# A change to a kernel

A Trainium2 kernel in Tile. Each change is traced through the code before it is run; then its result is given, and at the end why.

## The inputs

From the reference program:

~~~python
D_MODEL = 1024
BATCH = 1
SEQ = 2048
DEPTH = 1
DEC_BATCH = 1
DEC_SEQ = 32
PAST_LEN = 256
CHUNK = 64
BAND_CHUNKS = 8
A_WINDOW = BAND_CHUNKS * CHUNK
N_HEADS_A = 8
HEAD_DIM_A = 64
WIDTH_A = N_HEADS_A * HEAD_DIM_A
REL_CLIP = 256
N_HEADS_B = 4
KEY_DIM_B = 64
VAL_DIM_B = 128
WIDTH_BK = N_HEADS_B * KEY_DIM_B
WIDTH_BV = N_HEADS_B * VAL_DIM_B
GATE_RANK = 16
GATE_TAU = 16.0
GLA_BLOCK = 16
N_MEM = 256
N_HEADS_MEM = 4
HEAD_DIM_MEM = D_MODEL // N_HEADS_MEM
D_FF = -(-(8 * D_MODEL) // (3 * 256)) * 256
MIX_WIDTH = WIDTH_A + WIDTH_BV
IN_SIZES = (WIDTH_A, WIDTH_A, WIDTH_A, WIDTH_BK, WIDTH_BK, WIDTH_BV, GATE_RANK, WIDTH_BV)
IN_OFFSETS = tuple(int(v) for v in np.cumsum(IN_SIZES)[:-1])
IN_WIDTH = sum(IN_SIZES)
EPS = 1e-6
kernel_name = "hybrid_chunkband_gla_stream_step"
_drawn_inputs = setup_inputs
def setup_inputs(seed: int = 0) -> dict:
    key = jax.random.key(seed)
    ks = iter(jax.random.split(key, 40))
    nrm = lambda shape, scale: jax.random.normal(next(ks), shape, jnp.float32) * scale
    gain = lambda shape: 1.0 + nrm(shape, 0.05)
    a_keep = min(A_WINDOW, PAST_LEN)
    L = DEPTH
    return {
        "x_prompt": nrm((BATCH, SEQ, D_MODEL), 1.0),
        "x_sample": nrm((DEC_BATCH, DEC_SEQ, D_MODEL), 1.0),
        "mem_prompt": nrm((BATCH, N_MEM, D_MODEL), 1.0),
        "cache_a_k": nrm((L, DEC_BATCH, a_keep, N_HEADS_A, HEAD_DIM_A), 1.0),
        "cache_a_v": nrm((L, DEC_BATCH, a_keep, N_HEADS_A, HEAD_DIM_A), 1.0),
        "state_gla": nrm((L, DEC_BATCH, N_HEADS_B, KEY_DIM_B, VAL_DIM_B), 1.0),
        "cache_mem_k": nrm((L, DEC_BATCH, N_MEM, N_HEADS_MEM, HEAD_DIM_MEM), 1.0),
        "cache_mem_v": nrm((L, DEC_BATCH, N_MEM, N_HEADS_MEM, HEAD_DIM_MEM), 1.0),
        "g_pre_mix": gain((L, D_MODEL)),
        "w_in": nrm((L, D_MODEL, IN_WIDTH), D_MODEL ** -0.5),
        "rel_bias": nrm((L, N_HEADS_A, 2 * REL_CLIP + 1), 0.2),
        "w_alpha2": nrm((L, GATE_RANK, WIDTH_BK), GATE_RANK ** -0.5),
        "b_alpha": nrm((L, WIDTH_BK), 0.1),
        "g_gla_out": gain((L, WIDTH_BV)),
        "w_o": nrm((L, MIX_WIDTH, D_MODEL), MIX_WIDTH ** -0.5),
        "g_post_mix": gain((L, D_MODEL)),
        "g_pre_mem": gain((L, D_MODEL)),
        "g_mem": gain((L, D_MODEL)),
        "w_mq": nrm((L, D_MODEL, D_MODEL), D_MODEL ** -0.5),
        "w_mk": nrm((L, D_MODEL, D_MODEL), D_MODEL ** -0.5),
        "w_mv": nrm((L, D_MODEL, D_MODEL), D_MODEL ** -0.5),
        "w_mo": nrm((L, D_MODEL, D_MODEL), D_MODEL ** -0.5),
        "g_post_mem": gain((L, D_MODEL)),
        "g_pre_ffn": gain((L, D_MODEL)),
        "w_ffn_gate": nrm((L, D_MODEL, D_FF), D_MODEL ** -0.5),
        "w_ffn_up": nrm((L, D_MODEL, D_FF), D_MODEL ** -0.5),
        "w_ffn_down": nrm((L, D_FF, D_MODEL), D_FF ** -0.5),
        "g_post_ffn": gain((L, D_MODEL)),
    }
def setup_inputs(seed=0):
    import zlib
    import numpy as np
    out = dict(_drawn_inputs(seed))
    spreads = {}
    factors = {}
    for name, (base, spread) in spreads.items():
        noise = np.random.default_rng([zlib.crc32(name.encode()), seed]).standard_normal(out[name].shape)
        drawn = base * np.exp(spread * noise) if base else spread * noise
        out[name] = __import__('jax').numpy.asarray(drawn.astype(out[name].dtype))
    for name, factor in factors.items():
        out[name] = (out[name] * factor).astype(out[name].dtype)
    return out
~~~

## The kernel

This version passes the check below. Parts that the changes do not touch are left out, as marked.

~~~python
from contextlib import ExitStack
from functools import partial
import concourse.bass as bass
import concourse.tile as tile
from concourse import mybir
from concourse._compat import with_exitstack
F32 = mybir.dt.float32
F32R = mybir.dt.float32r
AF = mybir.ActivationFunctionType
ALU = mybir.AluOpType
AX = mybir.AxisListType
PSUM = bass.MemoryType.PSUM
DRAM = bass.MemoryType.DRAM
P = 128
D = 1024
KT = D // P
# ... lines 17 to 26 left out
def even_split(total, cap):
    n = -(-total // cap)
    base = (total // n) // 2 * 2
    out = [base] * n
    left = total - base * n
    i = 0
    while left > 0:
        out[i] += 2
        left -= 2
# ... lines 36 to 39 left out
        self.tc, self.eng, self.on, self.last = tc, eng, False, None
# ... lines 41 to 53 left out
def encoder_step(ctx, tc, ins, outs):
    nc = tc.nc
    ACT, DVE, POOL, SP = nc.scalar, nc.vector, nc.gpsimd, nc.sync
# ... lines 57 to 59 left out
    dpool = ctx.enter_context(tc.tile_pool(name="dpool", bufs=1, space=DRAM))
    RW = dict(reuse_waits="tile")
# ... lines 62 to 71 left out
    def load_gain(gname):
        gt = cpool.tile([P, KT], F32, name=gname)
# ... lines 74 to 77 left out
    def split(hi, lo, src, lo_eng=None):
        ACT.copy(hi, src)
        if lo_eng is None:
            flip[0] += 1
            lo_eng = lo_set[0][flip[0] % len(lo_set[0])]
        lo_eng.tensor_tensor(out=lo, in0=src, in1=hi.bitcast(F32), op=ALU.subtract)
    def rstd_of(pool, ps_ap, n, count, name, bufs=2):
# ... lines 85 to 88 left out
    def norm_fm(pool, pspool, xs, n, name, tag="dense", rbufs=2):
        acc = pool.tile([P, n], F32, tag="nacc", name=name + "_acc")
        for k in range(KT):
# ... lines 92 to 97 left out
        ps = pspool.tile([P, 512], F32, tag=tag, name=name + "_ps")
        PE.matmul(ps[:, :n], lhsT=ones, rhs=acc, start=True, stop=True)
        return rstd_of(pool, ps[:, :n], n, D, name + "_r", rbufs)
    def apply_split(pool, xs, g, r, n, dst, name):
        for k in range(KT):
# ... lines 103 to 105 left out
            split(hi, lo, hf, POOL)
    def w_piece(wp, src, name, lo_eng=None):
        kk, m = src.shape[1], src.shape[2]
        with tc.high_priority(offset=PRI):
            raw = wp.tile([P, 544], F32, tag="wraw", name=name + "_r")[:, : kk * m].rearrange("p (k m) -> p k m", k=kk)
            SP.dma_start(raw, src)
            w = wp.tile([P, 2, 544], F32R, tag="wsp", name=name + "_s")
            hi = w[:, 0, : kk * m].rearrange("p (k m) -> p k m", k=kk)
            lo = w[:, 1, : kk * m].rearrange("p (k m) -> p k m", k=kk)
            split(hi, lo, raw, lo_eng)
        return hi, lo
    def load_w(wp, src, c0, width, name, lo_eng=None):
        kk = 544 // max(width, 128)
        res = []
        for k0 in range(0, KT, kk):
# ... lines 121 to 124 left out
    def mm3(ps, parts, first=True, last=True, skip=False):
# ... lines 126 to 130 left out
    def weave(*lists, lead=1.0):
        todo = [((i + 0.5) / len(items) * (1.0 if li else lead), li, i, it) for li, items in enumerate(lists) for i, it in enumerate(items)]
        return [it for *_, it in sorted(todo, key=lambda x: x[:3])]
    PB = [(0, 256), (512, 384), (1280, 400)]
    PBLK = [(s, 2 * h) for s, h in PB]
    BLK = [(0, 512), (512, 512), (1024, 512), (1536, 544)]
    NB = len(BLK)
# ... lines 138 to 148 left out
    h1d = [dpool.tile([D, n], F32, name=f"h1d{b}") for b, (_, n) in enumerate(BLK)]
    mkd = dpool.tile([D, NMEM], F32, name="mkd")
    mvd = dpool.tile([NMEM, D], F32, name="mvd")
    CB = [(i * 416, 416) for i in range(5)]
# ... lines 153 to 164 left out
    HK = KT // 2
# ... lines 166 to 201 left out
    with ExitStack() as ph:
        def pool(name, bufs, **kw):
            return ph.enter_context(tc.tile_pool(name=name, bufs=bufs, **RW, **kw))
# ... lines 205 to 211 left out
        py = pool("ppy", 3, space=PSUM)
# ... lines 213 to 230 left out
                        rst["ps", c] = pt.tile([P, 512], F32, tag="pt", name=f"xn{b}_{c}")
# ... lines 232 to 264 left out
        def operands(b, raw):
            h = PB[b][1]
            ops, tail = [], None
            if b == len(PB) - 1:
                tail = kp.tile([P, 2, KT, 32], F32R, name="tail")
                for (kh, c), r in raw.items():
                    t = tail[:, :, kh * HK : kh * HK + HK, c * 16 : c * 16 + 16]
                    split(t[:, 0], t[:, 1], r[:, :, h - 16 : h], DVE)
            def put(v, eng):
                m_ = mps[len(ops)].tile([P, 2, HK, 400], F32R, tag="mov", name=f"mi{b}_{len(ops)}")
                split(m_[:, 0, :, :h], m_[:, 1, :, :h], v, eng)
                ops.append((m_[:, 0, :, :h], m_[:, 1, :, :h]))
# ... lines 277 to 279 left out
            return wp.tile([P, WCH], F32, tag="wraw", name=name, bufs=4)
        def wsplit(v, name):
            kk, m = v.shape[1], v.shape[2]
            w = wp.tile([P, 2, WCH // 2], F32R, tag="wsp", name=name)[:, :, : kk * m].rearrange("p e (k m) -> p e k m", k=kk)
            split(w[:, 0], w[:, 1], v)
# ... lines 285 to 295 left out
        def weights_tm(col, low, name, tail):
            W = 264 if low else 256
            ops, extra = [], []
            with tc.high_priority(offset=PRI):
                raws = []
                for kq in range(2):
                    raw = []
                    for kh in range(2):
                        r = wtile(f"{name}_r{kh}{kq}")[:, : 4 * W].rearrange("p (k a m) -> p k a m", k=2, a=2)
# ... lines 305 to 325 left out
            Y = py.tile([P, 512], F32, tag="py", name=name + "_Y")[:, :h]
            Z = py.tile([P, 512], F32, tag="py", name=name + "_Z")[:, :h]
# ... lines 328 to 342 left out
        def tm_unit(b, ops, tail, col, low, dst, name):
            s, h = PB[b]
            W = 264 if low else 256
            nt = h // P
            w, extra = weights_tm(col, low, name, tail is not None)
            st = [stage(f"{name}_st{c}")[:, : nt * 2 * W].rearrange("p (t a m) -> p t a m", t=nt, a=2) for c in range(2)]
            cp = [cpp.tile([P, 800], F32, tag="cp", name=f"{name}_c{i}")[:, : nt * W].rearrange("p (t m) -> p t m", t=nt) for i in range(3)]
            bank = lambda p_, tag, nm: [p_.tile([P, 512], F32, tag=tag, name=f"{name}_{nm}{t}")[:, :W] for t in range(nt)]
            def prod(ps, i, t, first):
                mm3(ps, [((ops[i][0][:, k, t * P : t * P + P], ops[i][1][:, k, t * P : t * P + P]), tuple(x[:, k % 2] for x in w[i][k // 2])) for k in range(HK)], first, True, not first)
            def tail_prod(ps, ww, kh):
                mm3(ps[:32, :W], [((tail[:, 0, kh * HK + k], tail[:, 1, kh * HK + k]), tuple(x[:, k % 2] for x in ww[k // 2])) for k in range(HK)], kh == 0, True, kh == 1)
# ... lines 355 to 401 left out
            if tail is not None:
                sl = cpp.tile([P, 800], F32, tag="cp", name=name + "_tail")[:32, : 2 * W].rearrange("p (a m) -> p a m", a=2)
                for a in range(2):
                    ACT.copy(sl[:, a], T[a][:32, :W])
# ... lines 406 to 426 left out
        def keys(b, ops, u):
# ... lines 428 to 431 left out
            for a in range(2):
                c = 2 * u + a
                split(hi[:, a], lo[:, a], st[:, a])
# ... lines 435 to 467 left out
        def bias_head(h):
            fl = fls.pop(h)
            nb = fl[:, 640:1280]
            for j in range(2):
                ps = pt.tile([P, 512], F32, tag="pt", name=f"flp{h}_{j}")
                PE.matmul(ps[:, :320], lhsT=anti, rhs=fl[:, j * 320 : j * 320 + 320], start=True, stop=True)
                ACT.mul(nb[:, j * 320 : j * 320 + 320], ps[:, :320], -1.0)
            DVE.memset(nb[0:64, 576:640], BIG)
            DVE.memset(nb[64:128, 0:64], BIG)
            SP.dma_start(nbd[h], nb)
        items, raw = quarters(0, True)
        with tc.high_priority(offset=2 * PRI):
            for it in items:
                it()
        for b in range(len(PB)):
            ops, tail = operands(b, raw)
            units = [partial(tm_unit, b, ops, tail, 1024, True, vad[b], f"wva{b}")]
            units += [partial(queries, b, ops, u) for u in range(2)] + [partial(keys, b, ops, u) for u in range(2)]
            units += [partial(gla_qk, b, ops, 1536, qbd, 0.125, f"wqb{b}"), partial(gla_qk, b, ops, 1792, kbd, None, f"wkb{b}")]
            units += [partial(gates, b, ops, u) for u in range(2)]
            units += [partial(tm_unit, b, ops, tail, 2048, False, vbd[b], f"wvb{b}")]
            extra = []
            if b == 0:
                extra += [partial(load_gain, g) for g in ("g_post_mix", "g_pre_mem", "g_mem", "g_post_mem", "g_pre_ffn", "g_post_ffn")]
            if b == 1:
                extra += [bias_rows] + [f for h in range(HA) for f in (partial(bias_load, h), partial(bias_head, h))]
            if b + 1 < len(PB):
                items, raw = quarters(b + 1)
                extra += items
            for it in units[:1] + weave(units[1:-1], extra) + units[-1:]:
                it()
        SP.dma_start(outs["av_t"], vad[-1][256:])
    lo_set[0] = [POOL, DVE, POOL]
    wph = ctx.enter_context(ExitStack())
    wp = wph.enter_context(tc.tile_pool(name="wpool", bufs=4, **RW))
    with ExitStack() as ph:
        def pool(name, bufs, **kw):
            return ph.enter_context(tc.tile_pool(name=name, bufs=bufs, **RW, **kw))
        lp = pool("al", 2)
        kp = pool("ac", 1)
        up = pool("au", 4)
# ... lines 509 to 515 stand in the diff
        pm = pool("apm", 2, space=PSUM)
        pd = pool("apd", 1, space=PSUM)
        def xtile(name):
            return xp.tile([P, 1088], F32, tag="xw", name=name)
        rs = {}
        def stats(src, n, name):
            acc = kp.tile([P, 544], F32, tag="rs", name=name + "_r")[:, :n]
            rs[name] = acc
            def part(k):
                raw = sp.tile([P, 544], F32, tag="hr", name=f"{name}_x{k}")[:, :n]
                SP.dma_start(raw, src[k * P : (k + 1) * P, :])
                if k == 0:
                    ACT.activation(acc, raw, AF.Square)
                else:
                    sq = sp.tile([P, 544], F32, tag="st", name=f"{name}_sq{k}")[:, :n]
                    ACT.activation(sq, raw, AF.Square)
                    (POOL if k % 2 else DVE).tensor_tensor(out=acc, in0=acc, in1=sq, op=ALU.add)
                if k == KT - 1:
                    c0 = 0
                    for ci, cn in enumerate(even_split(n, 512)):
                        ps = pm.tile([P, 512], F32, tag="gla", name=f"{name}_n{ci}")
                        PE.matmul(ps[:, :cn], lhsT=ones, rhs=acc[:, c0 : c0 + cn], start=True, stop=True)
                        ACT.activation(acc[:, c0 : c0 + cn], ps[:, :cn], AF.Ln, bias=eps_t, scale=1.0 / D)
                        c0 += cn
                    ACT.activation(acc, acc, AF.Exp, scale=-0.5)
            return [partial(part, k) for k in range(KT)]
        def scaled(raw, src, k, g, r):
            SP.dma_start(raw, src[k * P : (k + 1) * P, :])
            if g is not None:
                DVE.scalar_tensor_tensor(out=raw, in0=raw, scalar=gains[g][:, k : k + 1], in1=r, op0=ALU.mult, op1=ALU.mult)
        def load_mov(src, n, name, order=range(KT), g=None, r=None):
            mv = {}
            for k in order:
                raw = sp.tile([P, 544], F32, tag="hr", name=f"{name}_r{k}")[:, :n]
                scaled(raw, src, k, g, r)
                m_ = mp.tile([P, 2, 544], F32R, tag="mov", name=f"{name}_{k}")
                split(m_[:, 0, :n], m_[:, 1, :n], raw)
                mv[k] = m_
            return mv
        def split_k(ks, kraw):
            for e in range(2):
                own, oth = slice(e * 64, e * 64 + 64), slice(64 - e * 64, 128 - e * 64)
                ACT.copy(ks[own, e], kraw[own])
                DVE.tensor_tensor(out=ks[oth, e], in0=kraw[own], in1=ks[own, e].bitcast(F32), op=ALU.subtract)
# ... lines 560 to 593 left out
        def load_q(t, n, c, name):
            (b, lo, hi, _), = pieces(PBLK, t, t + n)
            qd = lp.tile([P, 2, 256], F32R, tag="qd", name=name)
# ... lines 597 to 603 left out
        def scores(ps_out, qd, ql, ks, e, q0, nq, k0, ncol):
            for i, q in enumerate((qd, ql)):
                PE.matmul(ps_out, lhsT=q[:, e, q0 : q0 + nq], rhs=ks[:, e, k0 : k0 + ncol], start=i == 0, stop=i == 1)
# ... lines 607 to 625 left out
        def band_group(t0, c):
            tk0 = max(0, t0 - 4)
            g = {}
            def load():
                g["q"] = load_q(t0 * P, 256, c, f"q{t0}_{c}")
                ks = g["ks"] = lp.tile([P, 2, 768], F32R, tag="ks", name=f"ks{t0}_{c}")
                v = g["v"] = lp.tile([P, 6, P], F32, tag="v", name=f"v{t0}_{c}")
                for b, lo, hi, off in pieces(PBLK, tk0 * P, (t0 + 2) * P):
                    SP.dma_start(ks[:, :, off : off + hi - lo].bitcast(F32), kad[b][c][:, :, lo:hi])
                    SP.dma_start(v[:, off // P : (off + hi - lo) // P, :], vad[b][lo:hi, c * P : c * P + P].rearrange("(j p) d -> p j d", p=P))
                if t0 % 4 == 0:
                    nbs[c] = lp.tile([P, 2, 640], F32, tag="nb", name=f"nb{t0}_{c}")
                    SP.dma_start(nbs[c], nbd[2 * c : 2 * c + 2].rearrange("h p j -> p h j"))
                g["nb"] = nbs[c]
                g["osb"] = lp.tile([P, 256], F32, tag="osb", name=f"o{t0}_{c}", bufs=1)
            def unit(tt, e):
# ... lines 642 to 648 left out
                def first():
# ... lines 650 to 652 left out
                    for j in range(nh):
                        ps = pb.tile([P, 512], F32, tag="band", name=f"s{t}_{h}_{j}")
                        scores(ps[:, :w], *g["q"], g["ks"], e, tt * P, P, k0 + j * w, w)
                        halves.append(ps[:, :w])
                    u["pr"] = soft_unit(halves, g["nb"][:, e, 640 - ncol : 640], P, ncol, f"u{t}_{h}", POOL if e else DVE)
# ... lines 658 to 671 left out
        def band_sample(c):
# ... lines 673 to 675 left out
            def load():
                g["q"] = load_q(TP, TS, c, f"sq_{c}")
                ks = g["ks"] = lp.tile([P, 2, 768], F32R, tag="ks", name=f"sks_{c}")
                kc = up.tile([P, 640], F32, tag="sb", name=f"kc_{c}")[:, :NMEM]
                SP.dma_start(kc, ins["cache_k_t"][c * P : (c + 1) * P, :])
                split_k(ks[:, :, :NMEM], kc)
                SP.dma_start(ks[:, :, NMEM:NK].bitcast(F32), kad[bl][c][:, :, n0 : n0 + TS])
                v = g["v"] = lp.tile([P, 6, P], F32, tag="v", name=f"sv_{c}")
                SP.dma_start(v[:, 0:2, :], ins["cache_a_v"][0, 0].rearrange("(j p) h d -> p j (h d)", p=P)[:, :, c * P : (c + 1) * P])
                SP.dma_start(v[:TS, 2, :], vad[bl][n0 : n0 + TS, c * P : c * P + P])
                nb = g["nb"] = lp.tile([P, 2, 640], F32, tag="nb", name=f"snb_{c}")
                SP.dma_start(nb[:TS, :, :NK], nbd[2 * c : 2 * c + 2, :TS, 256 : 256 + NK].rearrange("h p j -> p h j"))
                g["osb"] = lp.tile([P, 256], F32, tag="osb", name=f"so_{c}", bufs=1)
            def unit(e):
                h = 2 * c + e
                u = {}
                def first():
                    ps = pb.tile([P, 512], F32, tag="band", name=f"ss_{h}")
                    scores(ps[:TS, :NK], *g["q"], g["ks"], e, 0, TS, 0, NK)
                    u["pr"] = soft_unit([ps[:TS, :NK]], g["nb"][:TS, e, :NK], TS, NK, f"su_{h}", DVE)
# ... lines 696 to 713 left out
        def gla_tile(tk, n, st, name):
            (b, lo, hi, _), = pieces(PBLK, tk, tk + n)
            ga = gp.tile([32, P], F32, tag="ga", name=name + "_ga", bufs=2)
            POOL.memset(ga, 1.0)
            SP.dma_start(ga[:16, :n], glow[b][:, lo:hi])
            kq = gp.tile([P, 2, 2, P], F32, tag="kq", name=name + "_kq", bufs=2)
# ... lines 720 to 722 left out
            v = gp.tile([P, 512], F32, tag="gv", name=name + "_v", bufs=2)
            SP.dma_start(v[:n], vbd[b][lo:hi])
            sg = gp.tile([P, 4, P], F32, tag="sg", name=name + "_sg", bufs=2)
# ... lines 726 to 730 left out
            la = gp.tile([P, 2, 256], F32, tag="la", name=name + "_la")
            laR = gp.tile([P, 2, 256], F32R, tag="laR", name=name + "_laR", bufs=2)
# ... lines 733 to 737 left out
            split(laR[:n, 0], laR[:n, 1], la[:n, 0], DVE)
# ... lines 739 to 742 left out
            for f in range(2):
                W = gp.tile([P, 9, P], F32, tag="W", name=f"{name}_W{f}", bufs=2)
                for i0, cnt in ((0, 4), (4, 4), (8, 1)) if n == P else ((0, 8),):
# ... lines 746 to 749 left out
                    ACT.activation(W[:, i0 : i0 + cnt, :n], ev, AF.Exp, scale=1.0 / 16.0)
                for l in range(l0, 8):
# ... lines 752 to 754 left out
                    wl = W[:, l, :n].rearrange("p (b s i) -> p s b i", s=2, i=h)
                    DVE.tensor_tensor(out=wl, in0=wl, in1=both, op=ALU.mult)
                cq = gp.tile([P, P], F32, tag="cq", name=f"{name}_cq{f}", bufs=2)
                POOL.tensor_tensor(out=cq[:, :n], in0=W[:, 0, :n], in1=kq[:, f, 1, :n], op=ALU.mult)
                POOL.tensor_tensor(out=W[:, i_suf, :n], in0=W[:, i_suf, :n], in1=kq[:, f, 0, :n], op=ALU.mult)
                Ws.append(W)
                cqs.append(cq)
                yield
            for f in range(2):
                W = Ws[f]
                for e in range(2):
# ... lines 766 to 768 left out
                    ms = gp.tile([P, 7, 64], F32, tag="ms", name=f"{name}_ms{h}")
                    sps = pm.tile([P, 8, 64], F32, tag="gla", name=f"{name}_s{h}")
                    at = at_p[h]
                    if n == P:
                        PE.matmul(sps[0:64, 7, :], lhsT=W[rs, 1, 0:64], rhs=W[rs, 1, 64:128], start=True, stop=True)
                        for li in range(7):
                            for bk in (slice(0, 64), slice(64, 128)):
                                lh, rh = (W[rs, 2 + li, bk], W[rs, 2 + li, bk]) if li < 6 else (kf[:, bk], qf[:, bk])
# ... lines 777 to 784 left out
                    else:
                        for li in range(6):
                            lh, rh = (W[rs, 3 + li, :n], W[rs, 3 + li, :n]) if li < 5 else (kf[:, :n], qf[:, :n])
# ... lines 788 to 794 left out
            kd = gp.tile([P, 2, P], F32, tag="kd", name=f"{name}_kd")
# ... lines 796 to 802 left out
            ob = gp.tile([P, 4, P], F32, tag="ob", name=name + "_ob")
            sm = gp.tile([P, 8], F32, tag="sm", name=name + "_sm")
# ... lines 805 to 821 left out
            for h in range(4):
                PE.transpose(tts[:, h, :n], ob[:n, h], ident[:n, :n])
            obT = gp.tile([P, 4, P], F32, tag="obT", name=name + "_obT")
            DVE.tensor_tensor(out=obT[:, :, :n], in0=tts[:, :, :n], in1=sg[:, :, :n], op=ALU.mult)
            SP.dma_start(od[b][512:1024, lo:hi].rearrange("(h p) n -> p h n", p=P), obT[:, :, :n])
        def states_out():
            for e in range(2):
                SP.dma_start(outs["gla_p"][0, 0].rearrange("(f e) d v -> e d f v", f=2)[e], state[e * 64 : e * 64 + 64, :, e, :])
                SP.dma_start(outs["gla_s"][0, 0].rearrange("(f e) d v -> e d f v", f=2)[e], state_s[e * 64 : e * 64 + 64, :, e, :])
        def mm3_steps(ps, parts, size=8):
            seq = [x for (lh, ll), (rh, rl) in parts for x in ((lh, rh), (lh, rl), (ll, rh))]
            for i, (a, b) in enumerate(seq):
                PE.matmul(ps, lhsT=a, rhs=b, start=i == 0, stop=i == len(seq) - 1)
                if i % size == size - 1 and i < len(seq) - 1:
                    yield
        def out_proj(b):
            s, n = BLK[b]
            chunks = even_split(n, 512)
            mv, y, ys, accs = {}, [], [], []
            order = (4, 5, 6, 7, 0, 1, 2, 3)
            def first():
                mv.update(load_mov(od[b], n, f"om{b}", order))
                y.extend(xtile(f"y1_{b}_{j}")[:, : 2 * n].rearrange("p (k n) -> p k n", k=2) for j in range(4))
                ys.extend(y[k // 2][:, k % 2] for k in range(KT))
                accs.append(xtile(f"acc1_{b}")[:, : 2 * n].rearrange("p (k n) -> p k n", k=2))
            def square(k, name):
                if k == 0:
                    ACT.activation(accs[0][:, 0], ys[0], AF.Square)
                else:
                    sq = sp.tile([P, 544], F32, tag="st", name=f"{name}_{b}_{k}")[:, :n]
                    ACT.activation(sq, ys[k], AF.Square)
                    DVE.tensor_tensor(out=accs[0][:, 0], in0=accs[0][:, 0], in1=sq, op=ALU.add)
            def rstd(name):
                acc, c0 = accs[0], 0
                for ci, cn in enumerate(chunks):
                    ps = pm.tile([P, 512], F32, tag="gla", name=f"{name}_{b}_ps{ci}")
                    PE.matmul(ps[:, :cn], lhsT=ones, rhs=acc[:, 0, c0 : c0 + cn], start=True, stop=True)
                    ACT.activation(acc[:, 1, c0 : c0 + cn], ps[:, :cn], AF.Ln, bias=eps_t, scale=1.0 / D)
                    c0 += cn
                ACT.activation(acc[:, 1], acc[:, 1], AF.Exp, scale=-0.5)
            def tile_m(m):
# ... lines 863 to 869 stand in the diff
                    if ci < len(chunks) - 1:
                        yield
                square(m, "sqa")
            def resid(j):
                acc = accs[0]
                for k in (2 * j, 2 * j + 1):
                    xr = sp.tile([P, 544], F32, tag="hr", name=f"x0r{b}_{k}")[:, :n]
                    SP.dma_start(xr, xt_in[k * P : (k + 1) * P, s : s + n])
                    DVE.scalar_tensor_tensor(out=ys[k], in0=ys[k], scalar=gains["g_post_mix"][:, k : k + 1], in1=acc[:, 1], op0=ALU.mult, op1=ALU.mult)
                    POOL.tensor_tensor(out=ys[k], in0=ys[k], in1=xr, op=ALU.add)
                    SP.dma_start(x1d[b][k * P : (k + 1) * P, :], ys[k])
                    square(k, "sqb")
            def scale(j):
                acc = accs[0]
                for k in (2 * j, 2 * j + 1):
                    DVE.scalar_tensor_tensor(out=ys[k], in0=ys[k], scalar=gains["g_pre_mem"][:, k : k + 1], in1=acc[:, 1], op0=ALU.mult, op1=ALU.mult)
                    SP.dma_start(h1d[b][k * P : (k + 1) * P, :], ys[k])
            fin = [partial(rstd, "sqa")] + [partial(resid, j) for j in range(4)] + [partial(rstd, "sqb")] + [partial(scale, j) for j in range(4)]
            return [first], [partial(tile_m, m) for m in range(KT)], fin
        def mem_kv():
            mv = []
            def first(tag):
                mv.clear()
                for k2 in range(KT // 2):
                    m_ = mp.tile([P, 2, 544], F32R, tag="mov", name=f"mm{tag}_{k2}")
                    for j in range(2):
                        raw = sp.tile([P, 544], F32, tag="hr", name=f"mm{tag}_r{k2}_{j}")[:, :NMEM]
                        scaled(raw, ins["mem_t"], 2 * k2 + j, "g_mem", rs["hm"])
                        v = m_[:, :, j * NMEM : (j + 1) * NMEM]
                        split(v[:, 0], v[:, 1], raw)
                        mv.append(v)
            def key(m):
                w = load_w(wp, ins["w_mk"][0], m * P, P, f"wmk{m}")
                ps = pd.tile([P, 512], F32, tag="dense", name=f"mkps{m}")
                yield from mm3_steps(ps[:, :NMEM], [(w[k], (mv[k][:, 0, :NMEM], mv[k][:, 1, :NMEM])) for k in range(KT)], 12)
                kf = sp.tile([P, 544], F32, tag="st", name=f"mkf{m}")
                DVE.tensor_copy(kf[:, :NMEM], ps[:, :NMEM])
                SP.dma_start(mkd[m * P : (m + 1) * P, :], kf[:, :NMEM])
                SP.dma_start(outs["mk_t"][m * P : (m + 1) * P, :], kf[:, :NMEM])
            def value(g4):
                w = load_w(wp, ins["w_mv"][0], g4 * 256, 256, f"wmv{g4}")
                for tt in range(2):
                    ps = pd.tile([P, 512], F32, tag="dense", name=f"mvps{g4}_{tt}")
                    yield from mm3_steps(ps[:, :256], [((mv[k][:, 0, tt * P : (tt + 1) * P], mv[k][:, 1, tt * P : (tt + 1) * P]), w[k]) for k in range(KT)], 12)
                    vf = sp.tile([P, 272], F32, tag="stt", name=f"mvf{g4}_{tt}")[:, :256]
                    DVE.tensor_copy(vf, ps[:, :256])
                    SP.dma_start(mvd[tt * P : (tt + 1) * P, g4 * 256 : (g4 + 1) * 256], vf)
                    SP.dma_start(outs["mem_v"][0, 0].rearrange("t h d -> t (h d)")[tt * P : (tt + 1) * P, g4 * 256 : (g4 + 1) * 256], vf)
                    if tt == 0:
                        yield
            return [partial(first, 0)] + [partial(key, m) for m in range(KT)], [partial(first, 1)] + [partial(value, g) for g in range(4)]
        def mem_q0():
# ... lines 922 to 931 stand in the diff
                SP.dma_start(qmd[0][m * P : (m + 1) * P, :], qf)
            return [first] + [partial(query, m) for m in range(KT)]
        gla_consts()
        for it in stats(ins["mem_t"], NMEM, "hm"):
            it()
        def steps(items):
            for it in items:
                r = it()
                if r is not None:
                    yield from r
                yield
        def take_steps(gen, n):
            for _ in range(n):
                next(gen, None)
        LAG = 2
        units, starts, loads = [], [], {}
        for b in range(NB):
            starts.append(len(units))
            t0 = BLK[b][0] // P
            groups = [band_group(t0 + 2 * (i % 2), i // 2) for i in range(8)]
            if b == NB - 1:
                for c in range(4):
                    groups.insert(2 + 3 * c, band_sample(c))
            for load, us in groups:
                loads[len(units)] = load
                units += us
        total = len(units)
        tiles = [gla_tile(t * P, P, state, f"g{t}") for t in range(TP // P)]
        tiles.insert(13, gla_tile(TP, TS, state_s, "gs"))
        next(tiles[0])
        order = []
        for i in range(len(tiles)):
            order += [i] * 7
            if i + 1 < len(tiles):
                order += [i + 1]
            order += [i] * 2
# ... lines 968 to 981 stand in the diff
                units[i][0]()
            if i >= LAG:
                units[i - LAG][1]()
            gen, n = dense[b]
            if off == 2 and b:
                take_steps(gen, 1)
            if off >= (5 if b > 1 else 3):
                k = -(-n // max(1, left))
                take_steps(gen, k)
                dense[b] = gen, n - k
            if i >= LAG:
                units[i - LAG][2]()
# ... lines 994 to 999 stand in the diff
                glad += 1
        for t in tiles:
            for _ in t:
                pass
        for gen, _ in dense:
# ... lines 1005 to 1014 stand in the diff
        hp = ph.enter_context(tc.tile_pool(name="bh", bufs=3, **RW))
        kv = ph.enter_context(tc.tile_pool(name="bkv", bufs=1, **RW))
        sp = ph.enter_context(tc.tile_pool(name="bs", bufs=2, **RW))
        mpa = ph.enter_context(tc.tile_pool(name="bma", bufs=6, **RW))
        mpb = ph.enter_context(tc.tile_pool(name="bmb", bufs=4, **RW))
        xp1 = ph.enter_context(tc.tile_pool(name="bx1", bufs=8, **RW))
        mp = ph.enter_context(tc.tile_pool(name="bmo", bufs=9, **RW))
        np_ = ph.enter_context(tc.tile_pool(name="bn", bufs=2, **RW))
        xps = [ph.enter_context(tc.tile_pool(name="bx0", bufs=8, **RW)), xp1]
        pd = ph.enter_context(tc.tile_pool(name="bpd", bufs=3, space=PSUM, **RW))
        pt = ph.enter_context(tc.tile_pool(name="bpt", bufs=1, space=PSUM, **RW))
        ps_ = ph.enter_context(tc.tile_pool(name="bps", bufs=2, space=PSUM, **RW))
        pv_ = ph.enter_context(tc.tile_pool(name="bpv", bufs=1, space=PSUM, **RW))
        pn = ph.enter_context(tc.tile_pool(name="bpn", bufs=1, space=PSUM, **RW))
        kTp = kv.tile([P, 2, KT, NMEM], F32R, name="kTp")
        vTp = kv.tile([P, 2, 2, D], F32R, name="vTp")
        def load_kv():
            for q in range(4):
                raw = sp.tile([P, 2, NMEM], F32, tag="kvr", name=f"kr{q}", bufs=3)
                SP.dma_start(raw, mkd[q * 256 : (q + 1) * 256, :].rearrange("(m p) n -> p m n", p=P))
                split(kTp[:, 0, 2 * q : 2 * q + 2], kTp[:, 1, 2 * q : 2 * q + 2], raw)
            for q in range(4):
                raw = sp.tile([P, 2, NMEM], F32, tag="kvr", name=f"vr{q}", bufs=3)
                SP.dma_start(raw, mvd[:, q * 256 : (q + 1) * 256].rearrange("(t p) n -> p t n", p=P))
                split(vTp[:, 0, :, q * 256 : (q + 1) * 256], vTp[:, 1, :, q * 256 : (q + 1) * 256], raw)
        def mem_h(b):
            s, n = CB[b]
            mv = []
            for k in range(KT):
                raw = hp.tile([P, 416], F32, tag="hr", name=f"h1_{b}_{k}")
                for bb, lo, hi, off in pieces(BLK, s, s + n):
                    SP.dma_start(raw[:, off : off + hi - lo], h1d[bb][k * P : (k + 1) * P, lo:hi])
                m_ = (mpa if k < 5 else mpb).tile([P, 2, 416], F32R, tag="mov", name=f"m2_{b}_{k}")
                split(m_[:, 0], m_[:, 1], raw)
                mv.append(m_)
            return mv
        def mem_q(b, mv, m):
            w = load_w(wp, ins["w_mq"][0], m * P, P, f"wmq{b}_{m}")
            ps = pd.tile([P, 512], F32, tag="dense", name=f"mqps{b}_{m}")
            mm3(ps[:, : CB[b][1]], [(w[k], (mv[k][:, 0], mv[k][:, 1])) for k in range(KT)])
            qo = sp.tile([P, 416], F32, tag="qo", name=f"qo{b}_{m}", bufs=1)
            ACT.mul(qo, ps[:, : CB[b][1]], 0.0625)
            SP.dma_start(qmd[b][m * P : (m + 1) * P, :], qo)
        def mem_attn(b):
# ... lines 1059 to 1065 left out
            def queries(h):
                q2 = []
                qfs = []
                for m in (2 * h, 2 * h + 1):
                    qf = sp.tile([P, 416], F32, tag="qf", name=f"qf{b}_{m}", bufs=3)
                    SP.dma_start(qf, qmd[b][m * P : (m + 1) * P, :])
                    q_ = sp.tile([P, 2, 416], F32R, tag="qsp", name=f"q2{b}_{m}", bufs=4)
                    split(q_[:, 0], q_[:, 1], qf, DVE)
# ... lines 1074 to 1076 left out
            def head(h, q2, qfs):
                if npr < n:
                    vs = sp.tile([P, 2, NMEM], F32, tag="kvr", name=f"vs{h}", bufs=3)
                    SP.dma_start(vs, ins["cache_mem_v"][0, 0].rearrange("(j p) h d -> p j h d", p=P)[:, :, h, :])
                    ksT = sp.tile([P, 2, NMEM], F32, tag="kvr", name=f"ksT{h}", bufs=3)
                    SP.dma_start(ksT, ins["cache_mk_t"][h * 256 : h * 256 + 256, :].rearrange("(j p) n -> p j n", p=P))
                prT = sp.tile([P, 2, 416], F32, tag="prT", name=f"prT{b}_{h}")
                for qi, (q0, nq, who) in enumerate(qt):
                    ps = ps_.tile([P, 512], F32, tag="sc", name=f"ms{b}_{h}_{qi}")
                    if who == "p":
                        mm3(ps[:nq, :NMEM], [((q2[j][:, 0, q0 : q0 + nq], q2[j][:, 1, q0 : q0 + nq]), (kTp[:, 0, 2 * h + j], kTp[:, 1, 2 * h + j])) for j in range(2)])
                    else:
                        for j in range(2):
                            PE.matmul(ps[:nq, :NMEM], lhsT=qfs[j][:, q0 : q0 + nq], rhs=ksT[:, j], start=j == 0, stop=j == 1)
                    st = sp.tile([P, 4], F32, tag="st4", name=f"mst{b}_{h}_{qi}", bufs=4)
                    DVE.tensor_reduce(out=st[:nq, 0:1], in_=ps[:nq, :NMEM], axis=AX.X, op=ALU.max, negate=True)
                    pr = sp.tile([P, NMEM], F32, tag="mpr", name=f"mpr{b}_{h}_{qi}", bufs=3)
# ... lines 1094 to 1099 left out
                    ACT.copy(prT[:, :, q0 : q0 + nq], pp[:, :2, :nq])
                prR = sp.tile([P, 2, 2, 416], F32R, tag="prR", name=f"prR{b}_{h}", bufs=1)
                split(prR[:, 0], prR[:, 1], prT, DVE)
                for j in range(2):
# ... lines 1104 to 1109 left out
                    m_ = ((mpa if len(mo) < 5 else mpb) if b == len(CB) - 1 else mp).tile([P, 2, 416], F32R, tag="mov", name=f"mo{b}_{h}_{j}")
                    ACT.copy(m_[:, 0], ps[:, :n])
                    DVE.tensor_tensor(out=m_[:, 1], in0=ps[:, :n], in1=m_[:, 0].bitcast(F32), op=ALU.subtract)
                    mo.append(m_)
            return mo, [lambda h=h: head(h, *queries(h)) for h in range(4)]
        def mem_out(b, mo):
            s, n = CB[b]
            y = []
            def tile_m(m):
                w = load_w(wp, ins["w_mo"][0], m * P, P, f"wmo{b}_{m}")
                ps = pd.tile([P, 512], F32, tag="dense", name=f"mops{b}_{m}")
                mm3(ps[:, :n], [(w[k], (mo[k][:, 0], mo[k][:, 1])) for k in range(KT)])
# ... lines 1122 to 1124 left out
            return [partial(tile_m, m) for m in range(KT)] + [partial(mem_fin, b, y)]
        def mem_fin(b, y):
            s, n = CB[b]
            last = b == len(CB) - 1
            with tc.high_priority(offset=2 * PRI if last else 0):
                r = norm_fm(np_, pn, y, n, f"n3_{b}")
                for k in range(KT):
                    xr = np_.tile([P, 416], F32, tag="xr", name=f"xr{b}_{k}")
                    for bb, lo, hi, off in pieces(BLK, s, s + n):
                        SP.dma_start(xr[:, off : off + hi - lo], x1d[bb][k * P : (k + 1) * P, lo:hi])
# ... lines 1135 to 1138 left out
                for k in range(KT):
# ... lines 1140 to 1142 left out
        mv = mem_h(1)
        out = []
        for b in range(len(CB)):
            mo, heads = mem_attn(b)
            fill = [partial(mem_q, b + 1, mv, m) for m in range(KT)] if b + 1 < len(CB) else out
            for it in weave(heads, fill, lead=QLEAD):
                it()
            if b + 2 < len(CB):
                mv = mem_h(b + 2)
            out = mem_out(b, mo)
            if b != len(CB) - 2:
                for it in out:
                    it()
# ... lines 1156 to 1158 left out
    with ExitStack() as ph:
        def pool(name, bufs):
            return ph.enter_context(tc.tile_pool(name=name, bufs=bufs, **RW))
        mps = {i: pool(f"cm{i}", 1) for i in (5, 6)}
        gp = pool("cg", 4)
        wp = pool("cw", 4)
        uu = pool("cu", UB)
        sp = pool("cs", 4)
        mps.update({i: pool(f"cm{i}", 1) for i in (4, 0, 1, 2, 3)})
# ... lines 1168 to 1170 left out
        pd = ph.enter_context(tc.tile_pool(name="cpd", bufs=6, space=PSUM, **RW))
        pt = ph.enter_context(tc.tile_pool(name="cpt", bufs=1, space=PSUM, **RW))
        pn = ph.enter_context(tc.tile_pool(name="cpn", bufs=1, space=PSUM, **RW))
        def stage(name):
            return gp.tile([P, HK, 348], F32, tag="stage", name=name)
        def ffn_raw(b):
            s, n = CF[b]
            raw = {}
            for kh, c in ((0, 0), (0, 1), (1, 1), (1, 0)):
                r = stage(f"hr{b}_{kh}{c}")
                for bb, lo, hi, off in pieces(CB, s + c * n, s + c * n + n):
                    SP.dma_start(r[:, :, off : off + hi - lo], h2d[bb][kh * 512 : kh * 512 + 512, lo:hi].rearrange("(k p) n -> p k n", p=P))
                raw[kh, c] = r[:, :, :n]
            return raw
        def ffn_ops(b, raw):
            n = CF[b][1]
            ops = []
            def put(src, eng):
                m_ = mps[len(ops)].tile([P, 2, HK, 348], F32R, tag="mov", name=f"mf{b}_{len(ops)}")
                split(m_[:, 0, :, :n], m_[:, 1, :, :n], src, eng)
                ops.append((m_[:, 0, :, :n], m_[:, 1, :, :n]))
            seven_mov(raw, put)
            return ops
        def unit_w(src, g, name):
            with tc.high_priority(offset=PRI):
                raw = []
                for kh in range(2):
                    r = wp.tile([P, HK, 2, P], F32, tag="wraw", name=f"{name}_r{kh}", bufs=WRB)
# ... lines 1199 to 1201 left out
                def put(q):
                    w = wp.tile([P, 2, HK, P], F32R, tag="wsp", name=f"{name}_s{len(ops)}", bufs=WSB)
                    split(w[:, 0], w[:, 1], raw[q])
# ... lines 1205 to 1211 left out
        def unit(w, m, n, name, dst):
            X, Y, Z = (pd.tile([P, 512], F32, tag="dense", name=f"{name}_{c}")[:, :n] for c in "XYZ")
            cp = [small(sp, "cp", f"{name}_c{i}", 4)[:, :n] for i in range(3)]
# ... lines 1215 to 1230 left out
        for b, (s, n) in enumerate(CF):
            ssqs, silu = {}, []
            acc = [xp.tile([P, KT, 348], F32, tag="acc", name=f"acc{b}_{ci}") for ci in range(2)]
            def gate_up(g, own=False):
                sg = {q: small(sp, "sg", f"sg{b}_{g}_{q[0]}{q[1]}", SGB)[:, :n] for q in QS}
# ... lines 1236 to 1240 left out
                u = [(gp if own else uu).tile([P, 2, 2, 348], F32R, tag="stage" if own else "u", name=f"u{b}_{g}_{j}") for j in range(2)]
                for q in QS:
                    DVE.tensor_tensor(out=sg[q], in0=sg[q], in1=up[q], op=ALU.mult)
                    ut = u[q[0]][:, :, q[1], :n]
                    split(ut[:, 0], ut[:, 1], sg[q], POOL)
                return u
            def down_w(f):
                row = []
                with tc.high_priority(offset=PRI):
                    raw_d = wp.tile([P, KT, P], F32, tag="wraw", name=f"wd{b}_{f}_r", bufs=WRB)
                    SP.dma_start(raw_d, ins["w_ffn_down"][0][f * P : (f + 1) * P, :].rearrange("p (k m) -> p k m", k=KT))
                    for q in range(2):
                        w = wp.tile([P, 2, HK, P], F32R, tag="wsp", name=f"wd{b}_{f}_{q}", bufs=WSB)
                        split(w[:, 0], w[:, 1], raw_d[:, q * HK : q * HK + HK])
                        row += [(w[:, 0, i], w[:, 1, i]) for i in range(HK)]
                return row
            def square(ci, m):
                if m == 0:
                    ssqs[ci] = small(np_, "nacc", f"ssq{b}_{ci}", 2)[:, :n]
                    ACT.activation(ssqs[ci], acc[ci][:, m, :n], AF.Square)
                else:
                    sq = small(np_, "nsq", f"sq{b}_{ci}_{m}", 1)[:, :n]
                    ACT.activation(sq, acc[ci][:, m, :n], AF.Square)
                    add(DVE, ssqs[ci], ssqs[ci], sq)
            def down(gs, us, cis=(1, 0), dn=None):
                dn = dn or [down_w(2 * g + j) for g in gs for j in range(2)]
                us = [ut for u in us for ut in u]
                for ci in cis:
                    for m in range(KT):
                        ps = pd.tile([P, 512], F32, tag="dense", name=f"pdn{b}_{gs[0]}_{m}_{ci}")
                        mm3(ps[:, :n], [(row[m], (ut[:, 0, ci, :n], ut[:, 1, ci, :n])) for row, ut in zip(dn, us)])
                        if gs[0] == 0:
                            DVE.tensor_copy(acc[ci][:, m, :n], ps[:, :n])
                        else:
                            add(DVE, acc[ci][:, m, :n], acc[ci][:, m, :n], ps[:, :n])
                        if gs[-1] == NF // 2 - 1:
                            square(ci, m)
                            if last and ci == 0:
                                ACT.mul(acc[ci][:, m, :n], acc[ci][:, m, :n], gains["g_post_ffn"][:, m : m + 1])
# ... lines 1280 to 1282 left out
            def load_x2(dst, kh, c0):
                for bb, lo, hi, off in pieces(CB, s + c0, s + c0 + n):
                    SP.dma_start(dst[:, :, off : off + hi - lo], x2d[bb][kh * 512 : kh * 512 + 512, lo:hi].rearrange("(k p) n -> p k n", p=P))
            def spare(i, name):
                return mps[i].tile([P, KT, 348], F32, tag="mov", name=name)
            def finish(ci, xrs):
                a = acc[ci]
                psn = pn.tile([P, 512], F32, tag="dense", name=f"n5_{b}_{ci}_ps")
                PE.matmul(psn[:, :n], lhsT=ones, rhs=ssqs[ci], start=True, stop=True)
                r = rstd_of(np_, psn[:, :n], n, D, f"n5_{b}_{ci}_r", 1)
                for kh in range(2):
                    xr = xrs(kh)
                    load_x2(xr, kh, ci * n)
# ... lines 1296 to 1299 left out
                    c0 = s + ci * n - (TL if last else 0)
                    SP.dma_start(outs["y_t"][kh * 512 : kh * 512 + 512, c0 : c0 + n].rearrange("(k p) n -> p k n", p=P), a[:, kh * HK : kh * HK + HK, :n])
            def residual_rows(ci):
                xr = spare(0, "xrl")
                for kh in range(2):
                    load_x2(xr[:, kh * HK : kh * HK + HK], kh, ci * n)
                res = []
                for i, (t, tn, _) in enumerate(rows(ci * n)):
# ... lines 1308 to 1315 left out
            def finish_rows(ci, xts):
                rw = rows(ci * n)
                psn = pd.tile([P, 512], F32, tag="dense", name="nl_ps")
                for i, (t, tn, _) in enumerate(rw):
                    PE.matmul(psn[:tn, i : i + 1], lhsT=ssqs[ci][:, t : t + tn], rhs=ones[:, 0:1], start=True, stop=True)
# ... lines 1321 to 1325 left out
                for hh in range(2):
                    for i, (t, tn, _) in enumerate(rw):
                        pst[i, hh] = pd.tile([P, 4, P], F32, tag="dense", name=f"ytl{i}_{hh}")
                        for j in range(4):
                            PE.transpose(pst[i, hh][:tn, j, :], acc[ci][:, hh * 4 + j, t : t + tn], ident)
                for i, (t, tn, dst) in enumerate(rw):
# ... lines 1332 to 1334 left out
                    SP.dma_start(outs["y_l"][dst : dst + tn, :].rearrange("t (a b) -> t a b", a=KT), xts[i][:tn])
# ... lines 1336 to 1349 left out
            if not last:
                down([NF // 2 - 1], [held])
                for ci in (1, 0):
                    finish(ci, lambda kh: stage(f"x2r{b}_{ci}_{kh}"))
# ... lines 1354 to 1390 left out
def kernel(**inputs):
# ... lines 1392 to 1412 left out
    host.update(_constants(_np))
# ... lines 1414 to 1427 left out
~~~

## The check

Each version is built for the chip and then run in the instruction-level simulator with its race detector on. The run must end, and the outputs must be finite and agree with the reference within bounds. A version can fail by a data race, a semaphore race, a deadlock, NaN or inf, wrong values, a read of memory that it has not written, or a refusal by the build. The simulator fills memory that was never written with NaN and refuses most reads of bytes that still belong to an earlier tile. Tile gives a tile its slot at its first write; tiles of one tag take their slots in the order in which the code first writes them, while other ready work may be reordered; a deadlock over slots is found when the kernel is built. The race detector takes semaphore waits and drains, with what follows from them, as order. Queue order serves between TensorE's matmuls and transposes, except in the row-tile case below; on another engine it does not order a compute instruction's write after an earlier compute instruction's read, whatever the distance. It also counts as data races, when nothing orders them, two engines on one PSUM bank and 32-partition quadrant, reads included; two matmuls from different row tiles of one tiling mode into one bank and quadrant; and two Pool instructions in which different Q7 cores both read or both write the same 16 partitions, the cores being counted from each operand's start partition. A wait on an engine's compute instruction covers its earlier compute instructions. Most reads of SBUF or PSUM bytes last written under another tensor's name are refused, padding included.

## Change 1, to the kernel above

~~~diff
--- before.py
+++ after.py
@@ -509,7 +509,7 @@
         gp = pool("ag", 1)
         sp = pool("as", 2)
         xp = pool("ax", 5)
-        mp = pool("am", 9)
+        mp = pool("am", 10)
         pb = pool("apb", 2, space=PSUM)
         pq = pool("apq", 2, space=PSUM)
         po_ = pool("apo", 1, space=PSUM)
@@ -863,7 +863,7 @@
                 w = load_w(wp, ins["w_o"][0], m * P, P, f"wo{b}_{m}")
                 c0 = 0
                 for ci, cn in enumerate(chunks):
-                    ps = pd.tile([P, 512], F32, tag="dense", name=f"wops{b}_{m}_{ci}")
+                    ps = (pb if b == NB - 1 else pd).tile([P, 512], F32, tag="band" if b == NB - 1 else "dense", name=f"wops{b}_{m}_{ci}")
                     yield from mm3_steps(ps[:, :cn], [(w[k], (mv[k][:, 0, c0 : c0 + cn], mv[k][:, 1, c0 : c0 + cn])) for k in order], 8 if len(chunks) == 1 else 12)
                     (ACT.copy if m % 2 else DVE.tensor_copy)(ys[m][:, c0 : c0 + cn], ps[:, :cn])
                     c0 += cn
@@ -922,10 +922,17 @@
             n = CB[0][1]
             mv = {}
             def first():
-                mv.update(load_mov(h1d[0][:, :n], n, "hq0"))
+                room = [(lp, "ks", 768), (lp, "nb", 640), (gp, "W", 576), (mp, "mov", 544)]
+                for k in range(KT):
+                    pl, tag, w = room[k // 2]
+                    raw = sp.tile([P, 544], F32, tag="hr", name=f"hq0_r{k}")[:, :n]
+                    SP.dma_start(raw, h1d[0][k * P : (k + 1) * P, :n])
+                    kw = {"bufs": 2} if tag == "W" else {}
+                    m_ = mv[k] = pl.tile([P, 2, w], F32R, tag=tag, name=f"hq0_{k}", **kw)
+                    split(m_[:, 0, :n], m_[:, 1, :n], raw)
             def query(m):
                 w = load_w(wp, ins["w_mq"][0], m * P, P, f"wmq0_{m}")
-                ps = pd.tile([P, 512], F32, tag="dense", name=f"mqps0_{m}")
+                ps = (pd, pb, pb)[m % 3].tile([P, 512], F32, tag=("dense", "band", "band")[m % 3], name=f"mqps0_{m}")
                 yield from mm3_steps(ps[:, :n], [(w[k], (mv[k][:, 0, :n], mv[k][:, 1, :n])) for k in range(KT)])
                 qf = sp.tile([P, 544], F32, tag="st", name=f"qf0_{m}")[:, :n]
                 ACT.mul(qf, ps[:, :n], 0.0625)
@@ -968,14 +975,14 @@
         kv1, kv2 = mem_kv()
         outp = [out_proj(b) for b in range(NB)]
         q0 = mem_q0()
-        dense = [(steps(kv1 + kv2), 2 + 8 * 2 + 4 * 4), (steps(outp[0][0] + outp[0][1]), 25), (steps(outp[1][0] + outp[1][1]), 25), (steps(outp[2][0] + outp[2][1] + q0), 26 + 24)]
+        dense = [(steps(kv1 + kv2), 2 + 8 * 2 + 4 * 4), (steps(outp[0][0] + outp[0][1]), 25), (steps(outp[1][0] + outp[1][1]), 25), (steps(outp[2][0] + outp[2][1]), 25)]
         ends = starts[1:] + [total]
         PE.on = True
         loads.pop(0)()
         done, glad = 0, 0
         for i in range(total + LAG):
             b = max(j for j in range(NB) if starts[j] <= min(i, total - 1))
-            off, left = i - starts[b], ends[b] - i
+            off, left = i - starts[b], ends[b] - i - (3 if b == NB - 1 else 0)
             if i + 1 in loads:
                 loads.pop(i + 1)()
             if i < total:
@@ -994,6 +1001,9 @@
             if b > 1 and off < 5:
                 for it in outp[b - 2][2][2 * off : 2 * off + 2]:
                     it()
+            if i >= total - 3:
+                for it in outp[2][2][2 * (i - total + 3) : 2 * (i - total + 4)]:
+                    it()
             want = -(-len(order) * (i + 1) // total)
             while glad < min(want, len(order)):
                 next(tiles[order[glad]], None)
@@ -1005,10 +1015,10 @@
             for _ in gen:
                 pass
         states_out()
-        for it in outp[2][2]:
-            it()
-        for _ in steps(outp[3][0] + outp[3][1] + outp[3][2]):
-            pass
+        q0[0]()
+        for it in outp[3][0] + outp[3][1] + weave(q0[1:], outp[3][2], lead=0.5):
+            for _ in steps([it]):
+                pass
         PE.on = False
     lo_set[0] = [POOL, DVE]
     with ExitStack() as ph:
~~~

### Trace

1. The diff, hunk by hunk.
- Pool "am" (`mp`, tag "mov", [P, 2, 544] F32R): bufs 9 to 10.
- `tile_m`: for b = 3 the accumulator comes from `pb`, tag "band", instead of `pd`.
- `mem_q0.first`: eight moving tiles take tags "ks", "nb", "W" and "mov", two each. `query` rotates over `pd`, `pb`, `pb`.
- `dense[3]` loses `q0`; its count becomes 25.
- `left` shrinks by 3 for b = 3.
- `outp[2][2]` is now called inside the loop from i = total − 3.
- Tail order: `q0[0]`, `outp[3][0]`, `outp[3][1]`, then queries woven with `outp[3][2]`.

2. Does SBUF still fit? The added slot is 2 × 544 × 4 = 4352 bytes a partition. The borrowed tags do not grow:
- "ks" is 2 × 768 × 4 = 6144, as before.
- "nb" is 2 × 640 × 4 = 5120, as before.
- "W" was 9 × 128 × 4 = 4608, and 2 × 576 × 4 = 4608.

Visible tenants of this phase, in bytes a partition:
- `wp`: 4 × 2176 + 4 × 4352 = 26112.
- `lp`: qd 4096, ks 12288, v 6144, nb 10240, osb 1024, together 33792.
- `up` "sb": 10240.
- `gp`: ga 1024, kq 4096, gv 4096, sg 4096, la 2048, laR 4096, W 9216, cq 1024, ms 1792, kd 1024, ob 2048, sm 32, obT 2048, together 36640.
- `sp`: hr 4352, st 4352, stt 2176, together 10880.
- `xp`: 21760.
- `mp`: 43520.
- `kp` "rs": 2176.

The sum is 185120. The Trainium skill, "SBUF — State Buffer", gives about 208 KiB usable, which leaves about 27,700 for tiles in left-out lines (`soft_unit`, constants, states, the second query tile). Those lines are left out, so the total cannot be completed. The printed lines show no overflow, but this is the open risk. PSUM is unchanged: 2 + 2 + 1 + 2 + 1 = 8 banks, and no tag is new.

3. Are all dense steps of block 2 emitted before `outp[2][2]`? A `tile_m` with one chunk has 24 matmuls at size 8. It yields at i = 7 and 15, plus the closing yield of `steps`, so 3 steps. Eight of them plus `first` make 25, which matches the constant.

Let T = total. With `left = T − i − 3`, at i = T − 4 left is 1 and k = n, so any remainder is taken. The last step runs `square(7, "sqa")` before its yield. At i = T − 3, left = 0, `max(1, left)` = 1, n = 0 and k = 0. Negative left behaves the same way, so there is no division fault. The projection of block 2 is complete in program order at least one trip before its finish starts.

4. Are all ten finish items called once, in order? The loop runs to i = T + 1.
- i = T − 3: slice [0:2], `rstd sqa`, `resid 0`.
- T − 2: [2:4].
- T − 1: [4:6], `resid 3`, `rstd sqb`.
- T: [6:8].
- T + 1: [8:10].

All ten are covered, and the removed tail loop called the same ten. For b = 3, `outp[1][2]` still runs at off 0 to 4, before `outp[2][0]` at off 5 and later (`off == 2 and b` takes one step earlier, at off 2, unchanged by the diff). `resid` uses "hr" and "st" tiles that are written and read within the call. `rstd` takes a "gla" tile, written and read by the Ln at once. Whether a `gla_tile` holds "gla" tiles over a yield is in left-out lines; `outp[b − 2][2]` already interleaves at the same position in the loop body, ahead of `next(tiles[...])`. The printed lines show no cycle.

5. Do the "xw" slots suffice? There are five slots and five tiles a block. Block 3's tiles are first written in `tile_m` in the tail, after `scale(3)` of block 2 at i = T + 1. The last readers of block 2's tiles precede them in program order, so each slot is released in time.

6. Can the borrowed slots deadlock? `q0[0]` runs after the loop, after `for t in tiles` drains, and after `states_out()`.
- All band groups have been emitted, so every reader of "ks" and "nb" tiles is earlier. Pool "al" has bufs 2 and takes two tiles per tag.
- "W" gets `bufs=2`, matching the original, and takes two tiles after the last GLA tile.
- No later code in the phase allocates these three tags, so holding them until the queries blocks nothing.
- "mov": `hq0_6` and `hq0_7` stay live until query 7. `load_mov(od[3], ...)` then takes eight more, read by all eight `tile_m`. Live together: 2 + 8 = 10 = bufs. Block 2's eight tiles have their last readers at i ≤ T − 4.

With ten slots the count closes exactly. No tile needs a slot held by the `hq0` pair, provided slots come from a free pool; with rotation the ten consecutive tiles also map to ten distinct slots.

7. Who writes the new bytes before the first read? `raw` is filled by `SP.dma_start(raw, h1d[0][k * P : (k + 1) * P, :n])` with n = 416 ≤ 512. `h1d[0]` is written by `scale` of block 0 at b = 2, off 3 and 4. The old call had g = None, so it applied no scaling either, and the values agree. `split(m_[:, 0, :n], m_[:, 1, :n], raw)` writes both halves under the name `hq0_k`. The matmuls read `mv[k][:, 0, :n]` and `mv[k][:, 1, :n]` only, so columns 416 and above, which hold earlier tiles' bytes, are never read. The engines are ACT and DVE or POOL on SBUF, with operands all at partition 0, which is legal. The order against earlier readers of the slot comes from Tile's release waits.

8. Is the "band" reuse sound? For b = 3, `even_split(544, 512)` gives 272 and 272. Each `wops3_m_ci` is a whole [P, 512] tile, opened with `start=i == 0` and evacuated by ACT or DVE before its release. The tail runs `for _ in steps([it])` to the end for each item, so no two generators interleave and at most one accumulation is open in program order. Queries: m = 0, 3, 6 use `pd` (one slot), the rest use `pb` (two slots), each read by `ACT.mul`. The Trainium skill, "PSUM — Partial Sum Buffer", warns that two engines on one bank and quadrant collide. Here each tile owns its bank and has one reader after the matmuls, and the next writer waits for the release. All matmuls use 128 rows, so no row tiles are involved.

9. Tail order. `weave` keeps the order within each list: queries at keys (i + 0.5)/16 and finish items at (i + 0.5)/10. `steps` handles both generators and None results. "st" (2 slots) is shared by `qf` and `sq`, each consumed within its own item. `qmd[0]` is read by `mem_attn(0)` in the next phase, which is later in program order. "wsp" has four slots; a 128-wide `load_w` uses kk = 4, so two pieces per item, unchanged.

10. Weighing. No printed line gives a race, a stale read or a slot cycle. The riskiest new access is the ten live "mov" tiles in the tail, closed by `pool("am", 10)`. The next is the reuse of "ks", "nb" and "W", closed by writes and reads both limited to `:n`. The remaining hazard is a build refusal for the 4352 extra bytes, which the printed tenants do not show. The forecast is a pass.

Verdict before the run: it passes the check (chance of passing: 66 in 100).

### Result

The version passed the check. It also gave the right result on a Trainium2 chip.

## Why change 1 passed

A near version deadlocked:

~~~text
DeadlockException: Deadlock detected!
Tile y1_3_0_15667 (needed by I-15721, InstTensorCopy from kernel.py::868) is waiting for a slot of tag 'xw' of pool 'ax' (bufs=5); all of that tag's slots are held by acc1_2_13111, y1_2_0_13107, y1_2_1_13108, y1_2_2_13109, y1_2_3_13110.
Tile wops3_1_0_15775 (needed by I-15776, InstMatmult from kernel.py::44) is waiting for a slot of tag 'band' of pool 'apb' (bufs=2); all of that tag's slots are held by wops3_0_0_15696, wops3_0_1_15722.
[cut]
~~~

From that version to this one:

~~~diff
--- before.py
+++ after.py
@@ -983,5 +983,5 @@
         for i in range(total + LAG):
             b = max(j for j in range(NB) if starts[j] <= min(i, total - 1))
-            off, left = i - starts[b], ends[b] - i
+            off, left = i - starts[b], ends[b] - i - (3 if b == NB - 1 else 0)
             if i + 1 in loads:
                 loads.pop(i + 1)()
@@ -1002,4 +1002,7 @@
                 for it in outp[b - 2][2][2 * off : 2 * off + 2]:
                     it()
+            if i >= total - 3:
+                for it in outp[2][2][2 * (i - total + 3) : 2 * (i - total + 4)]:
+                    it()
             want = -(-len(order) * (i + 1) // total)
             while glad < min(want, len(order)):
@@ -1014,5 +1017,5 @@
         states_out()
         q0[0]()
-        for it in weave(outp[3][0] + outp[3][1], outp[2][2]) + weave(q0[1:], outp[3][2], lead=0.5):
+        for it in outp[3][0] + outp[3][1] + weave(q0[1:], outp[3][2], lead=0.5):
             for _ in steps([it]):
                 pass
~~~

The tight place is tag "xw": `xp = pool("ax", 5)`, and each block's `first` takes five tiles, four `y1` and one `acc1`. By the code, block 2's tiles are released only after `scale`, so block 3's first copy gets no slot until `scale(0)` of block 2 has run. `if i >= total - 3` emits all ten items of `outp[2][2]` by i = total + 1, and the tail runs `outp[3][0] + outp[3][1]` afterwards. Inside the loop, `off >= (5 if b > 1 else 3)` does the same job for earlier blocks.

The near version used `weave(outp[3][0] + outp[3][1], outp[2][2])`. `tile_m(0)` has key 1.5/9 = 0.167 and `scale(0)` has key 0.65. The message shows the result: the `tensor_copy` into `y1_3_0` waits while `acc1_2` and `y1_2_0` to `y1_2_3` hold all five slots. `wops3_0_0` and `wops3_0_1` stay unevacuated, so `wops3_1_0` gets no "band" slot.

The message is cut before the cycle closes. The likely link is "st", whose tiles are first written in code order. The `sq` of `tile_m(1)` (key 0.278) needs block 3's `ys[1]`, and it precedes the `sq` tiles of `resid(2)` (key 0.35), which block 2 needs to finish. The build finds such a deadlock, so no program reached a chip.

The trace in hindsight. Step 5 decided it, with step 4's count of ten finish items: block 3's first "xw" write follows `scale(3)` of block 2. Step 10 ranked "mov" riskiest and omitted "xw", where the near version deadlocked; no run of this change with nine "mov" slots is shown.

One false clause, step 4: "before `outp[2][0]` at off 5 and later". `outp[2][0]` is the step taken at off 2; `outp[2][1]` starts at off 5. The sum in step 2 recounts to 185120.

Steps 2 (remaining SBUF tenants) and 4 ("gla" tiles held over a yield) rested on left-out lines. The pass settles both: the extra 4352 bytes fit and no slot cycle arose.

To carry over. When a change reorders or weaves the work of two blocks that each fill every slot of one tag, check that the earlier block's last readers are emitted before the later block's first write. If they are not, look for another shared tag whose write order ties those readers behind the waiting tile.
